# A change to a kernel

A Trainium2 kernel in Tile. Each change is traced through the code before it is run; then its result is given, and at the end why.

## The inputs

From the reference program:

~~~python
D_MODEL = 1024
BATCH = 1
SEQ = 256
DEPTH = 2
HEAD_DIM = 64
N_Q_HEADS = 16
N_KV_HEADS = 4
GROUP = N_Q_HEADS // N_KV_HEADS
WINDOW = 128
BLOCK = 128
ROT_DIM = HEAD_DIM // 4
ROPE_THETA = 500000.0
Q_WIDTH = N_Q_HEADS * HEAD_DIM
KV_WIDTH = N_KV_HEADS * HEAD_DIM
D_RNN = 1024
RNN_BLOCKS = 16
RNN_BW = D_RNN // RNN_BLOCKS
CONV_WIDTH = 4
LRU_C = 8.0
POOL_WINDOWS = (2, 4, 8, 16)
N_POOL_GROUPS = len(POOL_WINDOWS)
D_POOL = 1024
POOL_GW = D_POOL // N_POOL_GROUPS
N_BRANCHES = 3
D_FF = 4 * D_MODEL
EPS = 1e-6
NEG_INF = -1e30
D_IN = Q_WIDTH + 2 * KV_WIDTH + 2 * D_RNN + D_POOL + N_BRANCHES * D_MODEL
SPLITS = tuple(np.cumsum([Q_WIDTH, KV_WIDTH, KV_WIDTH, D_RNN, D_RNN, D_POOL]).tolist())
kernel_name = "hybrid_swa_rglru_pool_gated_block"
_drawn_inputs = setup_inputs
def setup_inputs(seed: int = 0) -> dict:
    key = jax.random.key(seed)
    ks = jax.random.split(key, 24)
    f32 = jnp.float32
    def nrm(k, shape, fan_in):
        return jax.random.normal(k, shape, f32) * (fan_in ** -0.5)
    def gain(k, shape):
        return 1.0 + 0.05 * jax.random.normal(k, shape, f32)
    L = DEPTH
    a0 = jax.random.uniform(ks[11], (L, D_RNN), f32, 0.9, 0.999)
    return {
        "x": jax.random.normal(ks[0], (BATCH, SEQ, D_MODEL), f32),
        "norm_mix_pre": gain(ks[1], (L, D_MODEL)),
        "norm_mix_post": gain(ks[2], (L, D_MODEL)),
        "w_in": nrm(ks[3], (L, D_MODEL, D_IN), D_MODEL),
        "attn_sinks": 0.5 * jax.random.normal(ks[4], (L, N_Q_HEADS), f32),
        "w_attn_br": nrm(ks[5], (L, Q_WIDTH, D_MODEL), Q_WIDTH),
        "conv_w": nrm(ks[6], (L, CONV_WIDTH, D_RNN), CONV_WIDTH),
        "conv_b": 0.01 * jax.random.normal(ks[7], (L, D_RNN), f32),
        "w_rg_a": nrm(ks[8], (L, RNN_BLOCKS, RNN_BW, RNN_BW), RNN_BW),
        "b_rg_a": 0.01 * jax.random.normal(ks[9], (L, D_RNN), f32),
        "w_rg_i": nrm(ks[10], (L, RNN_BLOCKS, RNN_BW, RNN_BW), RNN_BW),
        "b_rg_i": 0.01 * jax.random.normal(ks[12], (L, D_RNN), f32),
        "lru_lambda": jnp.log(a0) - jnp.log1p(-a0),
        "w_rnn_br": nrm(ks[13], (L, D_RNN, D_MODEL), D_RNN),
        "w_pool_groups": nrm(ks[14], (L, N_POOL_GROUPS, POOL_GW, POOL_GW), POOL_GW),
        "pool_scale": gain(ks[15], (L, D_POOL)),
        "w_pool_br": nrm(ks[16], (L, D_POOL, D_MODEL), D_POOL),
        "w_out": nrm(ks[17], (L, D_MODEL, D_MODEL), D_MODEL),
        "norm_mlp_pre": gain(ks[18], (L, D_MODEL)),
        "norm_mlp_post": gain(ks[19], (L, D_MODEL)),
        "w_mlp_up": nrm(ks[20], (L, D_MODEL, D_FF), D_MODEL),
        "w_mlp_down": nrm(ks[21], (L, D_FF, D_MODEL), D_FF),
    }
def setup_inputs(seed=0):
    import zlib
    import numpy as np
    out = dict(_drawn_inputs(seed))
    spreads = {}
    factors = {'attn_sinks': 4.217, 'conv_b': 4.258, 'b_rg_a': 62.322, 'b_rg_i': 39.283}
    for name, (base, spread) in spreads.items():
        noise = np.random.default_rng([zlib.crc32(name.encode()), seed]).standard_normal(out[name].shape)
        drawn = base * np.exp(spread * noise) if base else spread * noise
        out[name] = __import__('jax').numpy.asarray(drawn.astype(out[name].dtype))
    for name, factor in factors.items():
        out[name] = (out[name] * factor).astype(out[name].dtype)
    return out
~~~

## The kernel

This version passes the check below. Parts that the changes do not touch are left out, as marked.

~~~python
from contextlib import ExitStack
import numpy as np
import concourse.bacc as bacc
import concourse.bass as bass
import concourse.tile as tile
from concourse import mybir
from concourse.bass_utils import run_bass_kernel_spmd
F32 = mybir.dt.float32
F32R = mybir.dt.float32r
AF = mybir.ActivationFunctionType
ALU = mybir.AluOpType
PSUM = bass.MemoryType.PSUM
L = 2
D = 1024
T = 256
P = 128
NC_ = 8
EPS = 1e-6
WINDOWS = (2, 4, 8, 16)
HU_COLS = 1024
SQRT_2_PI = 0.7978845608028654
PG_PRE, PG_MLP, PCONVW, PCONVB, PBA, PBI, PLAM, PSCALE, PSINK = 0, 8, 16, 48, 56, 64, 72, 80, 88
NPAR = 104
def trunk(ctx, tc, x, wts, rgw, par, gpost, ctab, out):
    nc = tc.nc
    V, A, PE = nc.vector, nc.scalar, nc.tensor
    const = ctx.enter_context(tc.tile_pool(name="const", bufs=1))
    raws = ctx.enter_context(tc.tile_pool(name="raws", bufs=4))
    his = ctx.enter_context(tc.tile_pool(name="his", bufs=6))
    los = ctx.enter_context(tc.tile_pool(name="los", bufs=6))
    acts = ctx.enter_context(tc.tile_pool(name="acts", bufs=3))
    tmp = ctx.enter_context(tc.tile_pool(name="tmp", bufs=28))
    gpool = ctx.enter_context(tc.tile_pool(name="gpool", bufs=1))
    small = ctx.enter_context(tc.tile_pool(name="small", bufs=24))
    pa = ctx.enter_context(tc.tile_pool(name="pa", bufs=4, space=PSUM))
    pb = ctx.enter_context(tc.tile_pool(name="pb", bufs=4, space=PSUM))
    def ttile(shape, dt=F32, nm="t"):
        return tmp.tile(shape, dt, tag="t", name=nm)
    def stile(n, nm="s"):
        return small.tile([P, 16], F32, tag="s", name=nm)[:, 0:n]
    def bank(shape, nm="ps"):
        return pb.tile(shape, F32, tag="b", name=nm)
    def abank(shape, nm="pa"):
        return pa.tile(shape, F32, tag="a", name=nm)
    def split(hi, lo, src, scale=None):
        if scale is None:
            A.activation(hi, src, AF.Copy)
            V.tensor_tensor(out=lo, in0=src, in1=hi.bitcast(F32), op=ALU.subtract)
        else:
            A.activation(hi, src, AF.Copy, scale=scale)
            V.scalar_tensor_tensor(out=lo, in0=src, scalar=scale, in1=hi.bitcast(F32),
                                   op0=ALU.mult, op1=ALU.subtract)
    def mm3(o, lh, ll, rh, rl, start, stop, **kw):
        PE.matmul(o, lh, rh, start=start, stop=False, **kw)
# ... lines 55 to 73 stand in the diff
    def load_to(n):
        while st["load"] < min(n, NHU):
            i = st["load"]
            r = raws.tile([P, HU_COLS], F32, tag="raw", name=f"raw{i}")
            nc.sync.dma_start(r[:], wts[i])
            raw_t[i] = r
            st["load"] += 1
    def split_to(n):
        while st["split"] < min(n, NHU):
            i = st["split"]
            load_to(i + 1)
            r = raw_t.pop(i)
            wh = his.tile([P, HU_COLS], F32R, tag="wh", name=f"wh{i}")
            wl = los.tile([P, HU_COLS], F32R, tag="wl", name=f"wl{i}")
            split(wh[:], wl[:], r[:])
            hu_t[i] = (wh, wl)
            st["split"] += 1
        load_to(n + 3)
    def take(n):
        split_to(st["use"] + n)
        r = [hu_t.pop(st["use"] + i) for i in range(n)]
        st["use"] += n
# ... lines 96 to 101 stand in the diff
    def channel_consts():
        V.tensor_scalar(hb[:], prm[:, :, PBA:PBA + 16], 0.5, None, op0=ALU.mult)
        lam = prm[:, :, PLAM:PLAM + 8]
        c1 = stile(16).rearrange("p (l c) -> p l c", l=L)
        e = stile(16).rearrange("p (l c) -> p l c", l=L)
        s = stile(16).rearrange("p (l c) -> p l c", l=L)
        z = stile(16).rearrange("p (l c) -> p l c", l=L)
        q = stile(16).rearrange("p (l c) -> p l c", l=L)
        mx = stile(16).rearrange("p (l c) -> p l c", l=L)
        V.tensor_scalar(c1, lam, -1.0, None, op0=ALU.mult)
        V.tensor_scalar(mx, c1, 0.0, None, op0=ALU.max)
        V.tensor_tensor(out=c1, in0=c1, in1=lam, op=ALU.min)
        A.activation(e, c1, AF.Exp)
        V.tensor_scalar(s, e, 2.0, None, op0=ALU.add)
        V.reciprocal(z, s)
        V.tensor_tensor(out=s, in0=e, in1=z, op=ALU.mult)
        V.tensor_tensor(out=z, in0=s, in1=s, op=ALU.mult)
        V.tensor_scalar(q, z, 1.0 / 17, 1.0 / 15, op0=ALU.mult, op1=ALU.add)
        for n in (13, 11, 9, 7, 5, 3, 1):
            V.tensor_tensor(out=q, in0=q, in1=z, op=ALU.mult)
            V.tensor_scalar(q, q, 1.0 / n, None, op0=ALU.add)
        V.tensor_tensor(out=q, in0=q, in1=s, op=ALU.mult)
        V.scalar_tensor_tensor(out=q, in0=q, scalar=2.0, in1=mx, op0=ALU.mult, op1=ALU.add)
        V.tensor_scalar(kk[:], q, 2.0, None, op0=ALU.mult)
        V.tensor_scalar(nk2[:], q, -4.0, None, op0=ALU.mult)
    def to_features(tt, gain, hi, lo):
        for half in range(2):
            ps = bank([P, 4, P])
            for j in range(4):
                c = half * 4 + j
                PE.transpose(ps[:, j, :], h[:, tt, c * P:(c + 1) * P], ident)
            for j in range(4):
                c = half * 4 + j
                split(hi[:, c, tt * P:(tt + 1) * P], lo[:, c, tt * P:(tt + 1) * P], ps[:, j, :],
                      scale=gain[:, c:c + 1])
    def sumsq(srcs, scale=1.0):
        ss = stile(2)
        for i, s in enumerate(srcs):
            junk = ttile([P, 512], nm="junk")
            A.activation(junk[:], s, AF.Square, scale=scale, accum_out=ss[:, i:i + 1])
        tot = stile(1)
        V.tensor_tensor(out=tot, in0=ss[:, 0:1], in1=ss[:, 1:2], op=ALU.add)
        return tot
    def rsqrt(tot):
        sd = stile(1)
        r = stile(1)
        A.activation(sd, tot, AF.Sqrt, scale=1.0 / D, bias=eps)
        V.reciprocal(r, sd)
        return r
    def halves(tt):
        return [h[:, tt, 0:512], h[:, tt, 512:1024]]
    def add_normed(tt, banks, rs, gB):
        for nh in range(2):
            sl = slice(nh * 512, (nh + 1) * 512)
            t = ttile([P, 512], nm="pn")
            V.scalar_tensor_tensor(out=t[:], in0=banks[nh][:], scalar=rs, in1=gB[:, sl],
                                   op0=ALU.mult, op1=ALU.mult)
            V.tensor_tensor(out=h[:, tt, sl], in0=h[:, tt, sl], in1=t[:], op=ALU.add)
    def new_pair(nm):
        return (acts.tile([P, NC_, T], F32R, tag="hi", name=nm + "h"),
                acts.tile([P, NC_, T], F32R, tag="lo", name=nm + "l"))
    def w_unit(hus, xh, xl):
        ps = bank([P, 2, T])
        for n in range(2):
            for i, (wh, wl) in enumerate(hus):
                a = wh.rearrange("p (k n) -> p k n", k=4)
                b = wl.rearrange("p (k n) -> p k n", k=4)
                for k in range(4):
                    c = 4 * i + k
                    mm3(ps[:, n, :], a[:, k, n * P:(n + 1) * P], b[:, k, n * P:(n + 1) * P],
                        xh[:, c, :], xl[:, c, :], c == 0, c == 7)
        return ps
    def s_hu(ps, hu, xh, xl, c0, tt, start, stop):
        wh, wl = hu
        a = wh.rearrange("p (k n) -> p k n", k=2)
        b = wl.rearrange("p (k n) -> p k n", k=2)
        for k in range(2):
            tsl = slice(tt * P, (tt + 1) * P)
            mm3(ps, xh[:, c0 + k, tsl], xl[:, c0 + k, tsl], a[:, k, :], b[:, k, :],
                start and k == 0, stop and k == 1)
    uh = ul = None
    rstd = [None, None]
    def pre_mix(tt, l):
# ... lines 185 to 205 stand in the diff
            t2 = ttile([P, nh, 16], nm="rt2")
            V.tensor_tensor(out=t1[:], in0=x16, in1=cos_t[tt][:, 0:nh, :], op=ALU.mult)
            V.tensor_tensor(out=t2[:, :, 0:8], in0=t3[:, :, 8:16], in1=sin_t[tt][:, 0:nh, 0:8], op=ALU.mult)
            V.tensor_tensor(out=t2[:, :, 8:16], in0=t3[:, :, 0:8], in1=sin_t[tt][:, 0:nh, 8:16], op=ALU.mult)
            V.tensor_tensor(out=x16, in0=t1[:], in1=t2[:], op=ALU.add)
        def qkv_chunk(ch):
            hus = take(4)
            toks = []
            for tt in range(2):
# ... lines 215 to 220 stand in the diff
                t = ttile([P, 512], nm="qkv")
                A.activation(t[:], ps[:], AF.Copy, scale=rstd[tt] if ch == 0 else r8[tt])
# ... lines 223 to 228 stand in the diff
            ps = bank([P, 2, T])
            for j in range(2):
                for tt in range(2):
                    PE.transpose(ps[:, j, tt * P:(tt + 1) * P], toks[tt][:, (c0 + j) * P:(c0 + j + 1) * P], ident)
            t = ttile([P, 2, T], nm="qkT")
            A.activation(t[:], ps[:], AF.Copy)
            return t
        def bcast_rstd():
            ps = bank([P, T])
            for tt in range(2):
                dg = ttile([P, P], nm="dg")
                V.tensor_scalar(dg[:], ident, rstd[tt], None, op0=ALU.mult)
                PE.matmul(ps[:, tt * P:(tt + 1) * P], ones, dg[:], start=True, stop=True)
# ... lines 242 to 248 stand in the diff
                m = stile(8)
                snk = prm[:, l, PSINK + 8 * a:PSINK + 8 * a + 8]
                w = T if blk else P
                mk = mask if blk else mask[:, P:T]
                hp = 2 if blk else 4
                nb = 8 // hp
                sc = [abank([P, hp, w]) for _ in range(nb)]
                for j in range(4):
                    for b in range(2):
# ... lines 258 to 264 stand in the diff
                        hd = i * hp + j
                        V.tensor_tensor_reduce(out=ps[:, j, :], in0=ps[:, j, :], in1=mk, scale=1.0,
                                               scalar=snk[:, hd:hd + 1], op0=ALU.add, op1=ALU.max,
                                               accum_out=m[:, hd:hd + 1])
                negm = stile(8)
                V.tensor_scalar(negm, m, -1.0, None, op0=ALU.mult)
                es = stile(8)
                V.tensor_tensor(out=es, in0=snk, in1=m, op=ALU.subtract)
                sums = stile(8)
                pt = []
                for i in range(nb):
                    pr = ttile([P, hp, w], nm="pr")
                    for j in range(hp):
                        hd = i * hp + j
                        A.activation(pr[:, j, :], sc[i][:, j, :], AF.Exp, bias=negm[:, hd:hd + 1],
                                     accum_out=sums[:, hd:hd + 1])
                    pt.append(pr)
                A.activation(es, es, AF.Exp)
                V.tensor_tensor(out=sums, in0=sums, in1=es, op=ALU.add)
                rden = stile(8)
                V.reciprocal(rden, sums)
                for i in range(nb):
                    for j in range(hp):
                        hd = i * hp + j
                        V.tensor_scalar(pt[i][:, j, :], pt[i][:, j, :], rden[:, hd:hd + 1], None, op0=ALU.mult)
                g8["p"] = lambda hd: pt[hd // hp][:, hd % hp, :]
            def transp():
                for kt in range(2 if blk else 1):
                    for b in range(2):
                        ps = bank([P, 4, P])
                        for g in range(4):
                            PE.transpose(ps[:, g, :], g8["p"](4 * b + g)[:, kt * P:(kt + 1) * P], ident)
                        t = ttile([P, 4, P], nm="pT")
                        A.activation(t[:], ps[:], AF.Copy)
                        g8[b, kt] = t
            def pv():
                ps = bank([P, 4, P])
                nk = 2 if blk else 1
                for b in range(2):
                    for kt in range(nk):
                        kv = 2 * a + b
                        PE.matmul(ps[b * 64:b * 64 + 64, :, :], vt[kt][:, 256 + kv * 64:256 + kv * 64 + 64],
                                  g8[b, kt][:], start=(kt == 0), stop=(kt == nk - 1))
# ... lines 308 to 332 stand in the diff
            s = xp
            sh = 1
            lo_ix = 0
            while sh < w:
                lo_ix += sh
                s2 = ttile([P, 2, 272], nm="sw")
                V.tensor_tensor(out=s2[:, :, lo_ix:272], in0=s[:, :, lo_ix:272], in1=s[:, :, lo_ix - sh:272 - sh],
                                op=ALU.add)
                s = s2
                sh *= 2
            pd = ttile([P, 2, T], nm="pd")
            V.scalar_tensor_tensor(out=pd[:], in0=s[:, :, 16:272], scalar=1.0 / w, in1=xp[:, :, 16:272],
                                   op0=ALU.mult, op1=ALU.subtract)
            fx = ttile([P, 2, 16], nm="fx")
            V.tensor_tensor(out=fx[:, :, 0:w], in0=s[:, :, 16:16 + w],
                            in1=rcnt[:, 0:w].unsqueeze(1).to_broadcast([P, 2, w]), op=ALU.mult)
            V.tensor_tensor(out=pd[:, :, 0:w], in0=fx[:, :, 0:w], in1=xp[:, :, 16:16 + w], op=ALU.subtract)
            ph = ttile([P, 2, T], F32R, nm="ph")
            pl = ttile([P, 2, T], F32R, nm="pl")
# ... lines 352 to 399 stand in the diff
            A.activation(y2[:], y[:], AF.Square)
            V.tensor_scalar(y2[:], y2[:], 0.044715, 1.0, op0=ALU.mult, op1=ALU.add)
            V.tensor_tensor(out=y2[:], in0=y2[:], in1=y[:], op=ALU.mult)
            A.activation(y2[:], y2[:], AF.Tanh, scale=SQRT_2_PI)
            V.scalar_tensor_tensor(out=y[:], in0=y2[:], scalar=1.0, in1=y[:], op0=ALU.add, op1=ALU.mult)
            gel.append(y)
            ahead()
        rnh, rnl = new_pair("rn")
        tails = []
        def rnn_tail(j, t, av, v):
            A.activation(t[:], t[:], AF.Sqrt, scale=0.25)
            V.tensor_tensor(out=v[:], in0=v[:], in1=t[:], op=ALU.mult)
            for n in range(2):
# ... lines 413 to 423 stand in the diff
            xc = ttile([P, 2, T], nm="xc")
            for n in range(2):
                c = 2 * j + n
                A.activation(xc[:, n, :], xp[:, n, 0:T], AF.Identity,
                             scale=prm[:, l, PCONVW + c:PCONVW + c + 1], bias=prm[:, l, PCONVB + c:PCONVB + c + 1])
                for k in range(1, 4):
                    V.scalar_tensor_tensor(out=xc[:, n, :], in0=xp[:, n, k:k + T],
# ... lines 431 to 460 stand in the diff
        gB = gpool.tile([P, D], F32, tag="g", name="gB")
        nc.sync.dma_start(gB[:], gpost[l, 0])
        mix = [[abank([P, 512]) for _ in range(2)] for _ in range(2)]
        for i in range(4):
            hu, = take(1)
            for tt in range(2):
                s_hu(mix[tt][0][:], hu, mh, ml, 2 * i, tt, i == 0, i == 3)
            ahead()
# ... lines 469 to 486 stand in the diff
        yb = [[abank([P, 512]) for _ in range(2)] for _ in range(2)]
        def new_hidden():
            return (acts.tile([P, 2, 4, T], F32R, tag="hi", name="hid"))
# ... lines 490 to 495 stand in the diff
                    for i in range(2):
                        a = hus[2 * u + i][0].rearrange("p (k n) -> p k n", k=4)
                        b = hus[2 * u + i][1].rearrange("p (k n) -> p k n", k=4)
                        for k in range(4):
                            c = 4 * i + k
# ... lines 501 to 519 stand in the diff
                split(hid[:, 0, 2 * u:2 * u + 2, :], hid[:, 1, 2 * u:2 * u + 2, :], z[:])
                ahead()
            return hid
        def down(fc, hid):
            for nh in range(2):
                for i in range(2):
                    hu, = take(1)
                    for tt in range(2):
                        s_hu(yb[tt][nh][:], hu, hid[:, 0], hid[:, 1], 2 * i, tt, fc == 0 and i == 0, False)
                    ahead()
        hid = up_first()
        for fc in range(1, 8):
            nxt = up(fc)
            down(fc - 1, hid)
            hid = nxt
# ... lines 535 to 551 stand in the diff
    return w.reshape(2, 4, P, n, 256).transpose(3, 0, 2, 1, 4).reshape(2 * n, P, HU_COLS)
def _s_units(w):
    kh, n = w.shape[0] // 256, w.shape[1] // 512
    return w.reshape(kh, 2, P, n, 512).transpose(3, 0, 2, 1, 4).reshape(n, kh, P, HU_COLS)
def _cols(v):
    return np.asarray(v).reshape(-1, P).T
_HEADS = [8 * a + 4 * b + g for a in range(2) for g in range(4) for b in range(2)]
def _constants():
    c = np.zeros((P, 1041), np.float32)
    c[:, 0:128] = np.eye(P)
    c[:, 128:256] = 1.0
    q, k = np.arange(P)[:, None], np.arange(T)[None, :]
    c[:, 256:512] = np.where((k <= q + P) & (k > q), 0.0, -1e30)
    c[:, 512:528] = (1.0 / np.arange(1, 17)).astype(np.float32)
    inv = np.float32(500000.0) ** (-np.arange(0, 16, 2, dtype=np.float32) / np.float32(16))
    ang = np.arange(T, dtype=np.float32)[:, None] * inv[None, :].astype(np.float32)
    cos, sin = np.cos(ang), np.sin(ang)
    for i in range(2):
        sl = slice(i * P, (i + 1) * P)
        c[:, 528 + 128 * i:656 + 128 * i] = np.tile(np.concatenate([cos[sl], cos[sl]], 1), (1, 8))
        c[:, 784 + 128 * i:912 + 128 * i] = np.tile(np.concatenate([-sin[sl], sin[sl]], 1), (1, 8))
    c[:, 1040] = EPS
    return c
def _layout(i):
    qc = np.concatenate([np.arange(hd * 64, hd * 64 + 64) for hd in _HEADS])
    units, rg, par, gp = [], [], [], []
    for l in range(L):
        w = i["w_in"][l]
        o = np.cumsum([0, 1024, 256, 256, 1024, 1024, 1024, 1024, 1024, 1024])
        q, kv, xr, yr, pp = w[:, :1024][:, qc], w[:, 1024:1536], w[:, o[3]:o[4]], w[:, o[4]:o[5]], w[:, o[5]:o[6]]
        ga, gr, gpl = w[:, o[6]:o[7]], w[:, o[7]:o[8]], w[:, o[8]:o[9]]
        units.append(_s_units(kv)[0])
# ... lines 584 to 594 stand in the diff
        gated(gr, i["w_rnn_br"][l])
        for u in _s_units(i["w_out"][l]):
            units.append(u)
        up = _w_units(i["w_mlp_up"][l]).reshape(8, 4, P, HU_COLS)
        dn = _s_units(i["w_mlp_down"][l]).reshape(2, 8, 2, P, HU_COLS).transpose(1, 0, 2, 3, 4).reshape(8, 4, P, HU_COLS)
        units.append(up[0])
        for f in range(1, 8):
            units.append(up[f])
            units.append(dn[f - 1])
        units.append(dn[7])
        blk = np.zeros((4, P, 2, 2, P), np.float32)
        for gi, nm in enumerate(("w_rg_a", "w_rg_i")):
            for b in range(16):
                c, s = b // 2, (b % 2) * 64
                blk[c // 2, s:s + 64, gi, c % 2, s:s + 64] = i[nm][l][b]
        rg.append(blk)
        par.append(np.concatenate(
            [_cols(i["norm_mix_pre"][l]), _cols(i["norm_mlp_pre"][l])]
            + [_cols(i["conv_w"][l][t]) for t in range(4)]
            + [_cols(i[n][l]) for n in ("conv_b", "b_rg_a", "b_rg_i", "lru_lambda", "pool_scale")]
            + [np.broadcast_to(i["attn_sinks"][l], (P, 16))], axis=1))
        gp.append([np.broadcast_to(i[n][l], (P, D)) for n in ("norm_mix_post", "norm_mlp_post")])
    f = np.ascontiguousarray
    return {
        "x": f(i["x"].reshape(T, D)),
        "wts": f(np.concatenate(units, 0)),
        "rgw": f(np.stack(rg)),
        "par": f(np.stack(par, 1)),
        "gpost": f(np.array(gp)),
        "ctab": _constants(),
    }
def kernel(**inputs):
    arrays = _layout({k: np.asarray(v) for k, v in inputs.items()})
    nc = bacc.Bacc("TRN2", target_bir_lowering=False, num_devices=1)
    args = [nc.dram_tensor(n, a.shape, mybir.dt.from_np(a.dtype), kind="ExternalInput").ap()
            for n, a in arrays.items()]
    out = nc.dram_tensor("out", (T, D), F32, kind="ExternalOutput").ap()
# ... lines 632 to 634 left out
    return r.results[0]["out"].reshape(1, T, D)
~~~

## The check

Each version is built for the chip and then run in the instruction-level simulator with its race detector on. The run must end, and the outputs must be finite and agree with the reference within bounds. A version can fail by a data race, a semaphore race, a deadlock, NaN or inf, wrong values, a read of memory that it has not written, or a refusal by the build. The simulator fills memory that was never written with NaN and refuses most reads of bytes that still belong to an earlier tile. Tile gives a tile its slot at its first write; tiles of one tag take their slots in the order in which the code first writes them, while other ready work may be reordered; a deadlock over slots is found when the kernel is built.

## Change 1, to the kernel above

~~~diff
--- before.py
+++ after.py
@@ -55,19 +55,20 @@
         PE.matmul(o, lh, rl, start=False, stop=False, **kw)
         PE.matmul(o, ll, rh, start=False, stop=stop, **kw)
     h = const.tile([P, 2, D], F32, name="h")
-    for tt in range(2):
-        nc.sync.dma_start(h[:, tt, :], x[tt * P:(tt + 1) * P, :])
+    idt = const.tile([P, P], F32, name="idt")
     cst = const.tile([P, ctab.shape[1]], F32, name="cst")
     prm = const.tile([P, L, NPAR], F32, name="prm")
-    ident = cst[:, 0:128]
+    nc.sync.dma_start(h[:, 0, 0:512], x[0:P, 0:512])
+    nc.scalar.dma_start(idt[:], ctab[:, 0:P])
+    nc.sync.dma_start(h[:, 0, 512:1024], x[0:P, 512:1024])
+    nc.scalar.dma_start(prm[:], par)
+    ident = idt[:]
     ones = cst[:, 128:256]
     mask = cst[:, 256:512]
     rcnt = cst[:, 512:528]
     cos_t = [cst[:, 528 + 128 * i:528 + 128 * (i + 1)].rearrange("p (h d) -> p h d", d=16) for i in range(2)]
     sin_t = [cst[:, 784 + 128 * i:784 + 128 * (i + 1)].rearrange("p (h d) -> p h d", d=16) for i in range(2)]
     eps = cst[:, 1040:1041]
-    nc.sync.dma_start(cst[:], ctab)
-    nc.sync.dma_start(prm[:], par)
     NHU = wts.shape[0]
     st = {"load": 0, "split": 0, "use": 0}
     raw_t, hu_t = {}, {}
@@ -96,6 +97,19 @@
         return r
     def ahead():
         split_to(st["use"] + 2)
+    clock = {"n": 0}
+    due = []
+    def later(d, fn):
+        due.append((clock["n"] + d, fn))
+    def tick():
+        clock["n"] += 1
+        run = [f for n, f in due if n <= clock["n"]]
+        due[:] = [(n, f) for n, f in due if n > clock["n"]]
+        for f in run:
+            f()
+    def flush():
+        while due:
+            tick()
     hb = const.tile([P, L, 16], F32, name="hb")
     kk = const.tile([P, L, 8], F32, name="kk")
     nk2 = const.tile([P, L, 8], F32, name="nk2")
@@ -185,21 +199,18 @@
         to_features(tt, prm[:, l, PG_PRE:PG_PRE + 8], uh, ul)
         rstd[tt] = rsqrt(sumsq(halves(tt)))
     uh, ul = new_pair("u")
+    load_to(1)
+    pre_mix(0, 0)
+    load_to(2)
+    nc.sync.dma_start(h[:, 1, :], x[P:T, :])
     split_to(2)
-    for tt in range(2):
-        pre_mix(tt, 0)
-    channel_consts()
+    nc.scalar.dma_start(cst[:], ctab)
+    pending = [lambda: pre_mix(1, 0)]
     for l in range(L):
-        side = []
-        def step(n=1):
-            for _ in range(n):
-                if side:
-                    side.pop(0)()
         qT = {}
         vt = []
-        kT = None
+        kTs, rBs = [], []
         r8 = [None, None]
-        rB = None
         def rope(t3, tt, nh):
             x16 = t3[:, :, 0:16]
             t1 = ttile([P, nh, 16], nm="rt1")
@@ -215,6 +226,10 @@
                 ps = bank([P, 512])
                 for i in range(4):
                     s_hu(ps[:], hus[i], uh, ul, 2 * i, tt, i == 0, i == 3)
+                    if i == 2 and tt == 0:
+                        for f in pending:
+                            f()
+                        pending.clear()
                 if ch > 0 and r8[tt] is None:
                     r8[tt] = stile(1)
                     V.tensor_scalar(r8[tt], rstd[tt], 0.125, None, op0=ALU.mult)
@@ -223,6 +238,7 @@
                 n = 4 if ch == 0 else 8
                 rope(t[:, 0:n * 64].rearrange("p (h d) -> p h d", d=64), tt, n)
                 toks.append(t)
+                tick()
             ahead()
             return toks
         def transpose_qk(toks, c0):
@@ -242,7 +258,6 @@
             t = ttile([P, T], nm="rB")
             A.activation(t[:], ps[:], AF.Copy)
             return t
-        ath = atl = None
         def attn_group(a, blk):
             g8 = {}
             def scores():
@@ -258,7 +273,7 @@
                         hd = 4 * b + j
                         rows = slice(b * 64, b * 64 + 64)
                         PE.matmul(sc[hd // hp][:, hd % hp, :], qT[a, j // 2][rows, j % 2, blk * P:(blk + 1) * P],
-                                  kT[rows, a, 0:w], start=True, stop=True)
+                                  kTs[0][rows, a, 0:w], start=True, stop=True)
                 for i in range(nb):
                     ps = sc[i]
                     for j in range(hp):
@@ -308,25 +323,31 @@
                 sl = slice(blk * P, (blk + 1) * P)
                 split(ath[:, 4 * a:4 * a + 4, sl], atl[:, 4 * a:4 * a + 4, sl], ps[:])
             return [scores, transp, pv]
-        toks = qkv_chunk(0)
-        vt = toks
-        kT = transpose_qk(toks, 0)
-        rB = bcast_rstd()
+        vt = qkv_chunk(0)
+        if l == 0:
+            channel_consts()
+        def after_kv():
+            kTs.append(transpose_qk(vt, 0))
+            rBs.append(bcast_rstd())
+        later(1, after_kv)
         ath, atl = new_pair("at")
+        def q_transposes(a, toks):
+            for gp in range(2):
+                qT[a, gp] = transpose_qk(toks, 2 * gp)
         for a in range(2):
             toks = qkv_chunk(1 + a)
-            for gp in range(2):
-                qT[a, gp] = transpose_qk(toks, 2 * gp)
-            for blk in range(2):
-                side += attn_group(a, blk)
-            if a == 0:
-                step(1)
+            later(1, lambda a=a, toks=toks: q_transposes(a, toks))
+        for gi in range(4):
+            sc_, tr_, pv_ = attn_group(gi // 2, gi % 2)
+            later(3 + 4 * gi, sc_)
+            later(5 + 4 * gi, tr_)
+            later(7 + 4 * gi, pv_)
         def rBb():
-            return rB.unsqueeze(1).to_broadcast([P, 2, T])
+            return rBs[0].unsqueeze(1).to_broadcast([P, 2, T])
         pooled = []
         for j, w in enumerate(WINDOWS):
             ps = w_unit(take(2), uh, ul)
-            step()
+            tick()
             xp = ttile([P, 2, 272], nm="xp")
             nc.gpsimd.memset(xp[:, :, 0:16], 0.0)
             V.tensor_tensor(out=xp[:, :, 16:272], in0=ps[:], in1=rBb(), op=ALU.mult)
@@ -352,48 +373,58 @@
             split(ph[:], pl[:], pd[:])
             pooled.append((ph, pl))
             ahead()
+        merged = []
+        def gate():
+            ps = w_unit(take(2), uh, ul)
+            tick()
+            th = ttile([P, 2, T], nm="th")
+            V.tensor_tensor(out=th[:], in0=ps[:], in1=rBb(), op=ALU.mult)
+            A.activation(th[:], th[:], AF.Tanh, scale=0.5)
+            ahead()
+            return th
+        def project(j, th, xh, xl, last):
+            ps2 = w_unit(take(2), xh, xl)
+            tick()
+            if len(merged) < 4:
+                mg = ttile([P, 2, T], nm="mg")
+                V.scalar_tensor_tensor(out=mg[:], in0=th[:], scalar=1.0, in1=ps2[:], op0=ALU.add, op1=ALU.mult)
+                merged.append(mg)
+            else:
+                V.scalar_tensor_tensor(out=th[:], in0=th[:], scalar=1.0, in1=ps2[:], op0=ALU.add, op1=ALU.mult)
+                V.tensor_tensor(out=merged[j][:], in0=merged[j][:], in1=th[:], op=ALU.add)
+            if last:
+                split(mh[:, 2 * j:2 * j + 2, :], ml[:, 2 * j:2 * j + 2, :], merged[j][:], scale=0.5)
+            ahead()
+        def branch(xh, xl, last=False, first=None):
+            ths = [gate()]
+            if first:
+                first()
+            for j in range(4):
+                if j < 3:
+                    ths.append(gate())
+                project(j, ths[j], xh, xl, last)
         pmh, pml = new_pair("pm")
-        for i in range(2):
-            (wh, wl), = take(1)
-            a4 = wh.rearrange("p (g k n) -> p g k n", g=2, k=2)
-            b4 = wl.rearrange("p (g k n) -> p g k n", g=2, k=2)
-            for gg in range(2):
-                g = 2 * i + gg
-                ps = bank([P, 2, T])
-                for n in range(2):
-                    for k in range(2):
-                        mm3(ps[:, n, :], a4[:, gg, k, n * P:(n + 1) * P], b4[:, gg, k, n * P:(n + 1) * P],
-                            pooled[g][0][:, k, :], pooled[g][1][:, k, :], k == 0, k == 1)
-                for n in range(2):
-                    c = 2 * g + n
-                    split(pmh[:, c, :], pml[:, c, :], ps[:, n, :], scale=prm[:, l, PSCALE + c:PSCALE + c + 1])
-            ahead()
-        merged = []
-        def branch(xh, xl, last=False):
-            for j in range(4):
-                ps = w_unit(take(2), uh, ul)
-                step()
-                th = ttile([P, 2, T], nm="th")
-                V.tensor_tensor(out=th[:], in0=ps[:], in1=rBb(), op=ALU.mult)
-                A.activation(th[:], th[:], AF.Tanh, scale=0.5)
+        def pool_groups():
+            for i in range(2):
+                (wh, wl), = take(1)
+                a4 = wh.rearrange("p (g k n) -> p g k n", g=2, k=2)
+                b4 = wl.rearrange("p (g k n) -> p g k n", g=2, k=2)
+                for gg in range(2):
+                    g = 2 * i + gg
+                    ps = bank([P, 2, T])
+                    for n in range(2):
+                        for k in range(2):
+                            mm3(ps[:, n, :], a4[:, gg, k, n * P:(n + 1) * P], b4[:, gg, k, n * P:(n + 1) * P],
+                                pooled[g][0][:, k, :], pooled[g][1][:, k, :], k == 0, k == 1)
+                    for n in range(2):
+                        c = 2 * g + n
+                        split(pmh[:, c, :], pml[:, c, :], ps[:, n, :], scale=prm[:, l, PSCALE + c:PSCALE + c + 1])
                 ahead()
-                ps2 = w_unit(take(2), xh, xl)
-                step()
-                if len(merged) < 4:
-                    mg = ttile([P, 2, T], nm="mg")
-                    V.scalar_tensor_tensor(out=mg[:], in0=th[:], scalar=1.0, in1=ps2[:], op0=ALU.add, op1=ALU.mult)
-                    merged.append(mg)
-                else:
-                    V.scalar_tensor_tensor(out=th[:], in0=th[:], scalar=1.0, in1=ps2[:], op0=ALU.add, op1=ALU.mult)
-                    V.tensor_tensor(out=merged[j][:], in0=merged[j][:], in1=th[:], op=ALU.add)
-                if last:
-                    split(mh[:, 2 * j:2 * j + 2, :], ml[:, 2 * j:2 * j + 2, :], merged[j][:], scale=0.5)
-                ahead()
-        branch(pmh, pml)
+        branch(pmh, pml, first=pool_groups)
         gel = []
         for j in range(4):
             ps = w_unit(take(2), uh, ul)
-            step()
+            tick()
             y = ttile([P, 2, T], nm="yr")
             V.tensor_tensor(out=y[:], in0=ps[:], in1=rBb(), op=ALU.mult)
             y2 = ttile([P, 2, T], nm="y2")
@@ -413,11 +444,35 @@
                 V.tensor_tensor_scan(v[:, n, :], av[:, n, :], v[:, n, :], 0.0, ALU.mult, ALU.add)
             V.tensor_tensor(out=v[:], in0=v[:], in1=gel[j][:], op=ALU.mult)
             split(rnh[:, 2 * j:2 * j + 2, :], rnl[:, 2 * j:2 * j + 2, :], v[:], scale=0.5)
+        def rnn_gates(j, rg, xc):
+                tr = ttile([P, 2, T], nm="tr")
+                ti = ttile([P, 2, T], nm="ti")
+                av = ttile([P, 2, T], nm="av")
+                for gi, dst in ((0, tr), (1, ti)):
+                    pg = bank([P, 2, T])
+                    for n in range(2):
+                        PE.matmul(pg[:, n, :], rg[:, gi, n, :], xc[:, n, :], start=True, stop=True)
+                    for n in range(2):
+                        c = 2 * j + n
+                        A.activation(dst[:, n, :], pg[:, n, :], AF.Tanh, scale=0.5,
+                                     bias=hb[:, l, 8 * gi + c:8 * gi + c + 1])
+                V.tensor_scalar(tr[:], tr[:], 1.0, 0.0, op0=ALU.add, op1=ALU.max)
+                for n in range(2):
+                    c = 2 * j + n
+                    A.activation(av[:, n, :], tr[:, n, :], AF.Exp, scale=nk2[:, l, c:c + 1])
+                    A.activation(tr[:, n, :], tr[:, n, :], AF.Tanh, scale=kk[:, l, c:c + 1])
+                V.scalar_tensor_tensor(out=ti[:], in0=ti[:], scalar=1.0, in1=xc[:], op0=ALU.add, op1=ALU.mult)
+                V.scalar_tensor_tensor(out=ti[:], in0=av[:], scalar=1.0, in1=ti[:], op0=ALU.add, op1=ALU.mult)
+                tails.append((j, tr, av, ti))
+                if j % 2 == 1:
+                    for tl in tails:
+                        rnn_tail(*tl)
+                    tails.clear()
         for j in range(4):
             rg = ttile([P, 2, 2, P], nm="rg")
             nc.sync.dma_start(rg[:], rgw[l, j])
             ps = w_unit(take(2), uh, ul)
-            step()
+            tick()
             xp = ttile([P, 2, 272], nm="xr")
             nc.gpsimd.memset(xp[:, :, 0:3], 0.0)
             V.tensor_tensor(out=xp[:, :, 3:259], in0=ps[:], in1=rBb(), op=ALU.mult)
@@ -431,30 +486,7 @@
                                            scalar=prm[:, l, PCONVW + 8 * k + c:PCONVW + 8 * k + c + 1],
                                            in1=xc[:, n, :], op0=ALU.mult, op1=ALU.add)
             ahead()
-            tr = ttile([P, 2, T], nm="tr")
-            ti = ttile([P, 2, T], nm="ti")
-            av = ttile([P, 2, T], nm="av")
-            for gi, dst in ((0, tr), (1, ti)):
-                pg = bank([P, 2, T])
-                for n in range(2):
-                    PE.matmul(pg[:, n, :], rg[:, gi, n, :], xc[:, n, :], start=True, stop=True)
-                for n in range(2):
-                    c = 2 * j + n
-                    A.activation(dst[:, n, :], pg[:, n, :], AF.Tanh, scale=0.5,
-                                 bias=hb[:, l, 8 * gi + c:8 * gi + c + 1])
-            V.tensor_scalar(tr[:], tr[:], 1.0, 0.0, op0=ALU.add, op1=ALU.max)
-            for n in range(2):
-                c = 2 * j + n
-                A.activation(av[:, n, :], tr[:, n, :], AF.Exp, scale=nk2[:, l, c:c + 1])
-                A.activation(tr[:, n, :], tr[:, n, :], AF.Tanh, scale=kk[:, l, c:c + 1])
-            V.scalar_tensor_tensor(out=ti[:], in0=ti[:], scalar=1.0, in1=xc[:], op0=ALU.add, op1=ALU.mult)
-            V.scalar_tensor_tensor(out=ti[:], in0=av[:], scalar=1.0, in1=ti[:], op0=ALU.add, op1=ALU.mult)
-            tails.append((j, tr, av, ti))
-            if j % 2 == 1:
-                for tl in tails:
-                    rnn_tail(*tl)
-                tails = []
-        step(99)
+            later(1, lambda j=j, rg=rg, xc=xc: rnn_gates(j, rg, xc))
         branch(ath, atl)
         mh, ml = new_pair("mg")
         branch(rnh, rnl, last=True)
@@ -469,18 +501,22 @@
         hus = take(4)
         uh, ul = new_pair("m")
         msq = [None, None]
-        for tt in range(2):
-            for i in range(4):
-                s_hu(mix[tt][1][:], hus[i], mh, ml, 2 * i, tt, i == 0, i == 3)
+        def mix_chain(tt):
             rs = rsqrt(sumsq([mix[tt][0][:], mix[tt][1][:]]))
             add_normed(tt, mix[tt], rs, gB)
+        def mlp_in(tt):
             to_features(tt, prm[:, l, PG_MLP:PG_MLP + 8], uh, ul)
-        for tt in range(2):
             tot = sumsq(halves(tt))
             V.tensor_scalar(tot, tot, 1.0 / D, EPS, op0=ALU.mult, op1=ALU.add)
             r2 = stile(1)
             V.reciprocal(r2, tot)
             msq[tt] = r2
+        for tt in range(2):
+            for i in range(4):
+                s_hu(mix[tt][1][:], hus[i], mh, ml, 2 * i, tt, i == 0, i == 3)
+                if tt == 1 and i == 2:
+                    mlp_in(0)
+            mix_chain(tt)
         ahead()
         gB = gpool.tile([P, D], F32, tag="g", name="gB2")
         nc.sync.dma_start(gB[:], gpost[l, 1])
@@ -490,6 +526,12 @@
         def up_first():
             hus = take(4)
             hid = new_hidden()
+            zs = []
+            def hidden_T(tt):
+                p2 = bank([P, 4, P])
+                for j in range(4):
+                    PE.transpose(p2[:, j, :], zs[tt][:, j * P:(j + 1) * P], ident)
+                split(hid[:, 0, :, tt * P:(tt + 1) * P], hid[:, 1, :, tt * P:(tt + 1) * P], p2[:])
             for tt in range(2):
                 ps = bank([P, 512])
                 for u in range(2):
@@ -501,19 +543,21 @@
                             tsl = slice(tt * P, (tt + 1) * P)
                             mm3(ps[:, u * 256:(u + 1) * 256], uh[:, c, tsl], ul[:, c, tsl], a[:, k, :], b[:, k, :],
                                 c == 0, c == 7)
+                        if tt == 0 and u == 1 and i == 0:
+                            mlp_in(1)
                 z = ttile([P, 512], nm="z")
                 A.activation(z[:], ps[:], AF.Relu)
                 V.tensor_tensor(out=z[:], in0=z[:], in1=z[:], op=ALU.mult)
-                p2 = bank([P, 4, P])
-                for j in range(4):
-                    PE.transpose(p2[:, j, :], z[:, j * P:(j + 1) * P], ident)
-                split(hid[:, 0, :, tt * P:(tt + 1) * P], hid[:, 1, :, tt * P:(tt + 1) * P], p2[:])
+                zs.append(z)
+            later(1, lambda: hidden_T(0))
+            later(1, lambda: hidden_T(1))
             ahead()
             return hid
         def up(fc):
             hid = new_hidden()
             for u in range(2):
                 ps = w_unit(take(2), uh, ul)
+                tick()
                 z = ttile([P, 2, T], nm="z")
                 A.activation(z[:], ps[:], AF.Relu)
                 A.activation(z[:], z[:], AF.Square)
@@ -535,17 +579,21 @@
         hus = take(4)
         if l + 1 < L:
             uh, ul = new_pair("u")
+        def mlp_chain(tt):
+            rs = rsqrt(sumsq([yb[tt][0][:], yb[tt][1][:]], scale=msq[tt]))
+            V.tensor_tensor(out=rs, in0=rs, in1=msq[tt], op=ALU.mult)
+            add_normed(tt, yb[tt], rs, gB)
         for tt in range(2):
             for nh in range(2):
                 for i in range(2):
                     s_hu(yb[tt][nh][:], hus[2 * nh + i], hid[:, 0], hid[:, 1], 2 * i, tt, False, i == 1)
-            rs = rsqrt(sumsq([yb[tt][0][:], yb[tt][1][:]], scale=msq[tt]))
-            V.tensor_tensor(out=rs, in0=rs, in1=msq[tt], op=ALU.mult)
-            add_normed(tt, yb[tt], rs, gB)
-            if l + 1 < L:
-                pre_mix(tt, l + 1)
-            else:
+                    if tt == 1 and nh == 1 and i == 0 and l + 1 < L:
+                        pre_mix(0, l + 1)
+            mlp_chain(tt)
+            if l + 1 == L:
                 nc.sync.dma_start(out[tt * P:(tt + 1) * P, :], h[:, tt, :])
+        if l + 1 < L:
+            pending.append(lambda l=l: pre_mix(1, l + 1))
         ahead()
 def _w_units(w):
     n = w.shape[1] // 256
@@ -584,11 +632,16 @@
         for u in _s_units(q):
             units.append(u)
         units.append(_w_units(pp))
-        units.append(i["w_pool_groups"][l].reshape(2, 2, 2, P, 256).transpose(0, 3, 1, 2, 4).reshape(2, P, HU_COLS))
-        def gated(g, b):
-            a, c = _w_units(g).reshape(4, 2, P, HU_COLS), _w_units(b).reshape(4, 2, P, HU_COLS)
-            units.append(np.stack([a, c], 1).reshape(16, P, HU_COLS))
-        gated(gpl, i["w_pool_br"][l])
+        pg = i["w_pool_groups"][l].reshape(2, 2, 2, P, 256).transpose(0, 3, 1, 2, 4).reshape(2, P, HU_COLS)
+        def gated(g, b, first=()):
+            g, b = _w_units(g).reshape(4, 2, P, HU_COLS), _w_units(b).reshape(4, 2, P, HU_COLS)
+            units.append(g[0])
+            units.extend(first)
+            for j in range(4):
+                if j < 3:
+                    units.append(g[j + 1])
+                units.append(b[j])
+        gated(gpl, i["w_pool_br"][l], [pg])
         units.append(_w_units(yr))
         units.append(_w_units(xr))
         gated(ga, i["w_attn_br"][l][qc])
~~~

### Trace

1. Hunks in diff order.
 - Prologue: `h` now loads in pieces. A new `idt` tile [P, P] holds the identity, `prm` moves to the scalar queue, and the early `nc.sync.dma_start(cst[:], ctab)` is removed.
 - `clock`, `due`, `later`, `tick` and `flush` are added.
 - Before the layer loop the order is `load_to(1)`, `pre_mix(0, 0)`, `load_to(2)`, the load of `h[:, 1, :]`, `split_to(2)`, the `cst` load, then `pending`.
 - `qkv_chunk`: runs `pending` at `i == 2`, `tt == 0`, and ticks once per `tt`.
 - Attention: `kTs` and `rBs` become lists, and groups are deferred with `later`.
 - Pool loop, `gate`, `project`, `branch` and `pool_groups`: reordered use of weight units, tags "t", "b", "hi", "lo".
 - RNN: `rnn_gates` is deferred by one tick.
 - Mix and MLP: `mix_chain`, `mlp_in`, `hidden_T`, `mlp_chain`, with `pre_mix(0, l + 1)` inside the last down product.
 - `_layout`: `gated` now emits g and b interleaved, with `pg` after `g[0]`.

2. Prologue: who writes each constant before its first read? In code order the writes are `h[:, 0, 0:512]` (sync), `idt[:]` (scalar), `h[:, 0, 512:1024]` (sync) and `prm[:]` (scalar). `pre_mix(0, 0)` calls `to_features(0, prm[:, 0, 0:8], uh, ul)`. That reads `h[:, 0, ...]`, `ident = idt[:]` and a gain from `prm`. All three are written earlier in the code, so the dependency tracker orders these reads. The `idt` columns come from `ctab[:, 0:P]`, which `_constants` fills with `np.eye(P)`. This part closes.

3. The second line of `pre_mix` is `rstd[tt] = rsqrt(sumsq(halves(tt)))`. `sumsq` reads `h[:, 0, :]` only, as two 512-wide halves, and both are loaded. Then `rsqrt` issues `A.activation(sd, tot, AF.Sqrt, scale=1.0 / D, bias=eps)`. The context line in the first hunk keeps `eps = cst[:, 1040:1041]`. So which instruction writes column 1040 of `cst`?
 - The old `nc.sync.dma_start(cst[:], ctab)` has a minus in front.
 - The only remaining write is `nc.scalar.dma_start(cst[:], ctab)`, and it stands after `pre_mix(0, 0)`, `load_to(2)`, the `h[:, 1, :]` load and `split_to(2)`.
 - `idt` carries columns 0 to 127 only and is a different tile, so it cannot supply column 1040.
 
 Thus the first Sqrt reads 128 words of `cst` before any instruction in the code has written that tile.

4. Could scheduling move the DMA ahead of the Sqrt? Dependencies are recorded in the order the instructions are traced. At the Sqrt `cst` has no writer, so no read-after-write edge exists. When the DMA is traced, the Sqrt is an earlier reader, so any edge between them makes the DMA wait for the Sqrt. The scalar queue itself issues the Sqrt in code order ahead of the DMA, or with nothing that favours the right value. The bias is a per-partition pointer operand applied as `func(scale * in + bias)`, as the Trainium skill's ScalarE page states, so the operand is really fetched. A tile read before its first write has no written bytes: this is a read of unwritten memory.

5. Could another path define `eps` differently? `rsqrt` and the `eps` line are both outside the changed lines, and no hunk adds an `eps` memset. The deciding lines are all printed, and the read stays.

6. Remaining places: the clock in layer 0. `qkv_chunk(0)` ticks to 2, and `after_kv` is due at 3, which is the first tick of chunk 1. Chunk 1 ends at 4, `q_transposes(0)` is due at 5, chunk 2 ends at 6, and `q_transposes(1)` is due at 7. Scores fall at 9, 13, 17, 21, transposes at 11, 15, 19, 23, and pv at 13, 17, 21, 25. Ticks: pool windows 7 to 10, first `branch` 11 to 18, `gel` 19 to 22, xr 23 to 26. `rBs[0]` exists from tick 3 and is first read after tick 7. `rnn_gates(3)` is registered at 26 and due at 27, the first gate of `branch(ath, atl)`. pv ends at 25, before `ath` is read. `flush` is never called, yet nothing remains in `due` when its product is needed.

7. Tag "hi" has 3 slots. First writes run `u`, `pm` (after tick 11), `at` (tick 13), `rn` (tick 25), `mg`. `pm` is last read at tick 18, so `u`, `at`, `rn` make 3. `at` is finished before `mg`, giving `u`, `rn`, `mg`, again 3. In the MLP, `m` with two `hid` tiles makes 3, and `hidden_T(0)` and `hidden_T(1)` both run at the first tick of `up(1)`, before the first split into that call's own tile. The slots suffice.

8. Weight order: `branch` uses gate 0, `pool_groups`, gate 1, project 0, gate 2, project 1, gate 3, project 2, project 3. `gated` emits g0, `pg`, g1, b0, g2, b1, g3, b2, b3. They match, and for `ga` and `gr` the empty `first` gives the same sequence.

9. `pending`: with `tt == 0`, `i == 2` in chunk 0 it runs `pre_mix(1, 0)`, which sets `rstd[1]` and the second half of `uh` before `tt == 1` reads them. By then `cst` has a writer earlier in the code, so its `eps` read is sound. In layer 1 `uh` is already the new pair. The PSUM banks taken there are separate tiles from the open `ps` group. Only the first call, `pre_mix(0, 0)`, is exposed.

10. Weighing. The `eps` read in `pre_mix(0, 0)` comes among the first ScalarE instructions and precedes its only writer in the code, on every schedule. Were the bytes merely taken as they lie, NaN would go through the Sqrt into `rstd[0]`, but the unwritten read is met first. The deferred attention, slot counts and weight order all close. The forecast is a failure by reading `cst` before anything has written it.

Verdict before the run: it reads memory that it has not written, or goes out of bounds (chance of passing: 3 in 100).

### Result

The version read memory that it had not written, or went out of bounds.

~~~text
RuntimeError: Attempt to read data for sbuf tensor cst_87 (id: 8) accessed memory that's uninitialized
~~~

## Trying a fix

Step 3 found this fault. The message's `cst_87` is the tile `cst`, whose column 1040 is `eps`; the `AF.Sqrt` in `pre_mix(0, 0)` reads it before `nc.scalar.dma_start(cst[:], ctab)`. A separate, early-written `eps` tile supplies the value and keeps the late table load.

~~~diff
--- before.py
+++ after.py
@@ -69,5 +69,7 @@
     cos_t = [cst[:, 528 + 128 * i:528 + 128 * (i + 1)].rearrange("p (h d) -> p h d", d=16) for i in range(2)]
     sin_t = [cst[:, 784 + 128 * i:784 + 128 * (i + 1)].rearrange("p (h d) -> p h d", d=16) for i in range(2)]
-    eps = cst[:, 1040:1041]
+    epst = const.tile([P, 1], F32, name="epst")
+    nc.gpsimd.memset(epst[:], EPS)
+    eps = epst[:]
     NHU = wts.shape[0]
     st = {"load": 0, "split": 0, "use": 0}
~~~

The memset of `epst` stands before every `rsqrt`, so each Sqrt depends on a written tile and receives the same 1e-6. No other printed use of `cst` precedes its load, since `ident` is already `idt`. The new tile costs one word per partition before padding, which is small beside the spare space. The remaining risk is a second fault hidden in the deferred attention or slot order; the counts of tags "hi", "b" and "t" appear to fit. Chance of passing: 90 in 100.

The patched version passed the check.

The pass confirms that a separately written `eps` tile removes the unwritten read, and shows no second fault behind it in the simulator; the patched version was not run on a chip. The patch cures the fault and adds no order between the late table load and `pre_mix(0, 0)`. It gives up nothing of the change. Column 1040 of `ctab` is still filled and loaded, though no printed line reads it now.

## Why change 1 failed

The deciding rule comes from the check's statement and from how dependencies are recorded: a read gets its order from a write that stands earlier in the code, and a write traced later can only be made to follow the read. In the passing kernel the load of `cst` preceded every `pre_mix`, so each Sqrt waited for it.

A chip would be harmed too: ScalarE really fetches a pointer bias, as the Trainium skill's ScalarE page states, so leftover bytes would enter `rstd[0]` (not run).

The trace in hindsight. Step 3 decided it, and step 4 showed that no edge could bring the load forward; both hold. The recount agrees elsewhere: ticks 7 to 10, 11 to 18, 19 to 22 and 23 to 26, pv at 13, 17, 21 and 25, and three "hi" slots. The patched version keeps the deferred attention, slot use and weight order of steps 6 to 8, so its pass agrees with those closings in the simulator. The trace named no second fault, and none showed.

To carry over. When a constant table's load is moved later or split, list every slice taken from that table, including one-column scalars such as `eps` used inside helpers, and check that each has a writer before its first read.
